# A change to a kernel

A Trainium2 kernel in Tile. Each change is traced through the code before it is run; then its result is given, and at the end why.

## The reference

~~~python
import math
import jax, jax.numpy as jnp
from jax import lax
import numpy as np
D_MODEL = 1024
BATCH = 1
SEQ = 1024
DEPTH = 1
HG_HEADS = 4
HG_DK = 128
HG_DV = 128
HG_WIDTH = HG_HEADS * HG_DK
HG_CHUNK = 64
DA_HEADS = 4
DA_DQK = 64
DA_DV = 2 * DA_DQK
DA_WIDTH = DA_HEADS * DA_DV
DA_QBLOCK = 128
ALIBI_MAX_BIAS = 8.0
D_FF = ((8 * D_MODEL // 3 + 255) // 256) * 256
N_BRANCH = 2
EPS = 1e-6
IN_SIZES = (HG_HEADS * HG_DK, HG_HEADS * HG_DK, HG_HEADS * HG_DV, HG_HEADS * HG_DV,
            DA_HEADS * 2 * DA_DQK, DA_HEADS * 2 * DA_DQK, DA_HEADS * DA_DV,
            N_BRANCH * D_MODEL)
D_IN = sum(IN_SIZES)
kernel_name = "hybrid_hgrn2_diffattn_gated_block"
def _split_points():
    return tuple(int(v) for v in np.cumsum(np.array(IN_SIZES))[:-1])
def rmsnorm(x, gain):
    xf = x.astype(jnp.float32)
    y = xf * lax.rsqrt(jnp.mean(xf * xf, axis=-1, keepdims=True) + EPS)
    return (y * gain.astype(jnp.float32)).astype(x.dtype)
def hgrn2_mix(q_raw, f_raw, i_raw, g_raw, lb, out_gain):
    B, S, _ = q_raw.shape
    f32 = jnp.float32
    lb = lb.astype(f32)
    z = f_raw.astype(f32)
    log_f = jnp.logaddexp(jnp.log(lb), jnp.log1p(-lb) + jax.nn.log_sigmoid(z))
    k = (1.0 - lb) * jax.nn.sigmoid(-z)
    q = jax.nn.silu(q_raw.astype(f32))
    v = i_raw.astype(f32)
    n = S // HG_CHUNK
    def to_chunks(t, d):
        return t.reshape(B, n, HG_CHUNK, HG_HEADS, d).transpose(1, 0, 3, 2, 4)
    causal = jnp.tril(jnp.ones((HG_CHUNK, HG_CHUNK), dtype=bool))
    def step(state, xs):
        qc, kc, vc, lfc = xs
        b = jnp.cumsum(lfc, axis=-2)
        rel = b[..., :, None, :] - b[..., None, :, :]
        decay = jnp.exp(jnp.where(causal[:, :, None], rel, -jnp.inf))
        scores = jnp.einsum('bhtd,bhtsd,bhsd->bhts', qc, decay, kc)
        o = jnp.einsum('bhts,bhse->bhte', scores, vc) + jnp.einsum('bhtd,bhde->bhte', qc * jnp.exp(b), state)
        b_last = b[..., -1:, :]
        new_state = jnp.exp(b_last[..., 0, :])[..., None] * state + jnp.einsum(
            'bhsd,bhse->bhde', kc * jnp.exp(b_last - b), vc)
        return new_state, o
    s0 = jnp.zeros((B, HG_HEADS, HG_DK, HG_DV), f32)
    _, o = lax.scan(step, s0, (to_chunks(q, HG_DK), to_chunks(k, HG_DK),
                               to_chunks(v, HG_DV), to_chunks(log_f, HG_DK)))
    o = o.transpose(1, 0, 3, 2, 4).reshape(B, S, HG_HEADS, HG_DV)
    g = jax.nn.silu(g_raw.astype(f32)).reshape(B, S, HG_HEADS, HG_DV)
    o = rmsnorm(o, out_gain) * g
    return o.reshape(B, S, HG_HEADS * HG_DV).astype(q_raw.dtype)
def diff_attention(q_raw, k_raw, v_raw, lam, lam_init, subln_gain):
    B, S, _ = q_raw.shape
    f32 = jnp.float32
    q = q_raw.reshape(B, S, DA_HEADS, 2, DA_DQK).transpose(0, 2, 3, 1, 4)
    k = k_raw.reshape(B, S, DA_HEADS, 2, DA_DQK).transpose(0, 2, 3, 1, 4)
    v = v_raw.reshape(B, S, DA_HEADS, DA_DV).transpose(0, 2, 1, 3)
    nb = S // DA_QBLOCK
    qb = q.reshape(B, DA_HEADS, 2, nb, DA_QBLOCK, DA_DQK).transpose(3, 0, 1, 2, 4, 5)
    slopes = jnp.exp2(-ALIBI_MAX_BIAS / DA_HEADS * jnp.arange(1, DA_HEADS + 1, dtype=f32))
    key_pos = jnp.arange(S)
    scale = 1.0 / math.sqrt(DA_DQK)
    def block(args):
        qblk, idx = args
        s = jnp.einsum('bhcqd,bhckd->bhcqk', qblk, k).astype(f32) * scale
        dist = (idx * DA_QBLOCK + jnp.arange(DA_QBLOCK))[:, None] - key_pos[None, :]
        alibi = slopes[:, None, None] * dist.astype(f32)[None]
        s = jnp.where(dist >= 0, s - alibi[None, :, None], -jnp.inf)
        p = jax.nn.softmax(s, axis=-1)
        p = p[:, :, 0] - lam * p[:, :, 1]
        return jnp.einsum('bhqk,bhke->bhqe', p.astype(v.dtype), v)
    o = lax.map(block, (qb, jnp.arange(nb)))
    o = o.transpose(1, 0, 3, 2, 4).reshape(B, S, DA_HEADS, DA_DV)
    o = rmsnorm(o, subln_gain) * (1.0 - lam_init)
    return o.reshape(B, S, DA_WIDTH).astype(q_raw.dtype)
def setup_inputs(seed: int = 0) -> dict:
    key = jax.random.key(seed)
    ks = jax.random.split(key, 20)
    nrm = jax.random.normal
    def w(k, shape, fan_in):
        return nrm(k, shape, jnp.float32) * fan_in ** -0.5
    def gain(k, shape):
        return 1.0 + 0.02 * nrm(k, shape, jnp.float32)
    return {
        "x": nrm(ks[0], (BATCH, SEQ, D_MODEL), jnp.float32),
        "lower_bounds": 0.1 * nrm(ks[1], (DEPTH, HG_WIDTH), jnp.float32),
        "norm_mix_pre": gain(ks[2], (DEPTH, D_MODEL)),
        "norm_mix_post": gain(ks[3], (DEPTH, D_MODEL)),
        "norm_ffn_pre": gain(ks[4], (DEPTH, D_MODEL)),
        "norm_ffn_post": gain(ks[5], (DEPTH, D_MODEL)),
        "w_in": w(ks[6], (DEPTH, D_MODEL, D_IN), D_MODEL),
        "hg_out_norm": gain(ks[7], (DEPTH, HG_DV)),
        "da_subln": gain(ks[8], (DEPTH, DA_DV)),
        "lambda_q1": 0.1 * nrm(ks[9], (DEPTH, DA_DQK), jnp.float32),
        "lambda_k1": 0.1 * nrm(ks[10], (DEPTH, DA_DQK), jnp.float32),
        "lambda_q2": 0.1 * nrm(ks[11], (DEPTH, DA_DQK), jnp.float32),
        "lambda_k2": 0.1 * nrm(ks[12], (DEPTH, DA_DQK), jnp.float32),
        "w_up_a": w(ks[13], (DEPTH, HG_WIDTH, D_MODEL), HG_WIDTH),
        "w_up_b": w(ks[14], (DEPTH, DA_WIDTH, D_MODEL), DA_WIDTH),
        "w_out": w(ks[15], (DEPTH, D_MODEL, D_MODEL), D_MODEL),
        "w_ffn_gate": w(ks[16], (DEPTH, D_MODEL, D_FF), D_MODEL),
        "w_ffn_up": w(ks[17], (DEPTH, D_MODEL, D_FF), D_MODEL),
        "w_ffn_down": w(ks[18], (DEPTH, D_FF, D_MODEL), D_FF),
    }
def reference(x, lower_bounds, norm_mix_pre, norm_mix_post, norm_ffn_pre, norm_ffn_post,
              w_in, hg_out_norm, da_subln, lambda_q1, lambda_k1, lambda_q2, lambda_k2,
              w_up_a, w_up_b, w_out, w_ffn_gate, w_ffn_up, w_ffn_down):
    f32 = jnp.float32
    lb_all = jnp.cumsum(jax.nn.softmax(lower_bounds.astype(f32), axis=0), axis=0)
    lb_all = lb_all - lb_all[0:1]
    split_pts = _split_points()
    for l in range(DEPTH):
        h = rmsnorm(x, norm_mix_pre[l])
        proj = jnp.einsum('bsd,de->bse', h, w_in[l])
        q_a, f_a, i_a, g_a, q_b, k_b, v_b, gate_raw = jnp.split(proj, split_pts, axis=-1)
        y_a = hgrn2_mix(q_a, f_a, i_a, g_a, lb_all[l], hg_out_norm[l])
        lam_init = 0.8 - 0.6 * math.exp(-0.3 * l)
        lam = (jnp.exp(jnp.sum(lambda_q1[l].astype(f32) * lambda_k1[l].astype(f32)))
               - jnp.exp(jnp.sum(lambda_q2[l].astype(f32) * lambda_k2[l].astype(f32))) + lam_init)
        y_b = diff_attention(q_b, k_b, v_b, lam, lam_init, da_subln[l])
        gate_a, gate_b = jnp.split(jax.nn.sigmoid(gate_raw), N_BRANCH, axis=-1)
        merged = (gate_a * jnp.einsum('bsc,cd->bsd', y_a, w_up_a[l])
                  + gate_b * jnp.einsum('bsc,cd->bsd', y_b, w_up_b[l]))
        mix = jnp.einsum('bsd,de->bse', merged, w_out[l])
        x = x + rmsnorm(mix, norm_mix_post[l])
        h = rmsnorm(x, norm_ffn_pre[l])
        ff = jax.nn.silu(jnp.einsum('bsd,df->bsf', h, w_ffn_gate[l])) * jnp.einsum('bsd,df->bsf', h, w_ffn_up[l])
        ff = jnp.einsum('bsf,fd->bsd', ff, w_ffn_down[l])
        x = x + rmsnorm(ff, norm_ffn_post[l])
    return x
_drawn_inputs = setup_inputs
def setup_inputs(seed=0):
    import zlib
    import numpy as np
    out = dict(_drawn_inputs(seed))
    spreads = {}
    factors = {'norm_mix_post': 3.636,
     'norm_ffn_pre': 3.454,
     'norm_ffn_post': 16.277,
     'hg_out_norm': 16.819,
     'da_subln': 12.644,
     'lambda_q1': 5.228,
     'lambda_k1': 8.0,
     'lambda_q2': 8.0,
     'lambda_k2': 8.0}
    for name, (base, spread) in spreads.items():
        noise = np.random.default_rng([zlib.crc32(name.encode()), seed]).standard_normal(out[name].shape)
        drawn = base * np.exp(spread * noise) if base else spread * noise
        out[name] = __import__('jax').numpy.asarray(drawn.astype(out[name].dtype))
    for name, factor in factors.items():
        out[name] = (out[name] * factor).astype(out[name].dtype)
    return out
~~~

## The kernel

This version passes the check below. Parts that the changes do not touch are left out, as marked.

~~~python
import math
from contextlib import ExitStack
from functools import partial
from itertools import chain
import concourse.bass as bass
import concourse.tile as tile
from concourse import mybir
from concourse._compat import with_exitstack
from concourse.masks import make_identity
F32 = mybir.dt.float32
F32R = mybir.dt.float32r
U8 = mybir.dt.uint8
AF = mybir.ActivationFunctionType
ALU = mybir.AluOpType
P = 128
S = 1024
D = 1024
KT = D // P
HALF = 512
NH = 4
DEPTH = 1
D_FF = 2816
NF = D_FF // P
EPS = 1e-6
LAM_INIT = 0.8 - 0.6 * math.exp(-0.3 * 0)
SLOPES = [2.0 ** (-8.0 / NH * (h + 1)) for h in range(NH)]
GATES = (1, 2, 3, 4, 6)
HG_RATIO = (0.9, 1.5, 0.9, 1.2)
AT_RATIO = (1.1, 0.85, 1.0, 1.0)
WARM = 13
ORDER = (1, 5, 6, 2, 7, 3, 4)
DOWN_ORDER = (1, 5, 6, 3, 7, 2, 4)
AHEAD = 3
WO_AHEAD = 2
LAG = 4
EARLY = 4
CHUNKS = 4
PAIRS = 2 * CHUNKS
ROWS = range(2 * PAIRS, NF)
STEPS = (2, 8, 32)
ON_DVE = (0, 1, 4)
NMASK = 1 + 3 * len(STEPS)
HG_YIELD = (3, 2, 3)
V_PRE, V_HG, V_DA, V_LB = 0, 8, 9, 10
NVEC = 10 + 4
@with_exitstack
def block_kernel(ctx, tc, xT, x_nat, vecs, gains, lams, masks, m0, w_proj, w_v, w_up, w_out, w_gu, w_down, out):
    nc = tc.nc
    pe, dve, act, pool, sp = nc.tensor, nc.vector, nc.scalar, nc.gpsimd, nc.sync
    const = ctx.enter_context(tc.tile_pool(name="const", bufs=1))
    small = ctx.enter_context(tc.tile_pool(name="small", bufs=3))
    ctx.enter_context(tc.tile_pool(name="pad", bufs=1, side="right")).tile([P, 8], F32, name="pad")
    old = ctx.enter_context(ExitStack())
    wp = old.enter_context(tc.tile_pool(name="wp", bufs=3, side="right"))
    hts = ctx.enter_context(ExitStack())
    actp = hts.enter_context(tc.tile_pool(name="actp", bufs=16, side="right"))
    mix = ctx.enter_context(ExitStack())
    gwp = mix.enter_context(tc.tile_pool(name="gwp", bufs=2, side="right"))
    smx = mix.enter_context(tc.tile_pool(name="smx", bufs=1, side="right"))
    att = ctx.enter_context(ExitStack())
    dram = ctx.enter_context(tc.tile_pool(name="dram", bufs=1, space=bass.MemoryType.DRAM))
    psg = ctx.enter_context(tc.tile_pool(name="psg", bufs=4, space=bass.MemoryType.PSUM))
    psm = ctx.enter_context(tc.tile_pool(name="psm", bufs=4, space=bass.MemoryType.PSUM))
    def gbank():
        return psg.tile([P, HALF], F32, name="gbank")
    def mbank():
        return psm.tile([P, HALF], F32, name="mbank")
    ident = const.tile([P, P], F32, name="ident")
    make_identity(nc, ident)
    ones = const.tile([P, P], F32, name="ones")
    dve.memset(ones, 1.0)
    ones_r = const.tile([P, P], F32R, name="ones_r")
    dve.tensor_copy(out=ones_r, in_=ones)
    mhalf = const.tile([P, 8], F32, name="mhalf")
    pool.memset(mhalf, -0.5)
    eps = const.tile([P, 1], F32, name="eps")
    dve.memset(eps, EPS)
    warm = mbank()
    for _ in range(WARM):
        pe.matmul(warm[:, :P], lhsT=ones, rhs=ones, start=True, stop=True)
    vec = const.tile([P, NVEC], F32, name="vec")
    sp.dma_start(out=vec, in_=vecs)
    mask = const.tile([P, NMASK, 64], U8, name="mask")
    lamv = gwp.tile([P, S], F32, name="gw")[:, :256].rearrange("p (n c) -> p n c", n=4)
    plan, raws, ws, used, hi_copies, pows = [], [], [], [0], [], []
    def fetch_w(n):
        while len(raws) < min(n, len(plan)):
            raw = wp.tile([P, 1024], F32, name="w_raw")
            sp.dma_start(out=raw, in_=plan[len(raws)])
            raws.append(raw)
    def split_w(n):
        fetch_w(n)
        while len(ws) < min(n, len(plan)):
            raw = raws[len(ws)]
            hi = wp.tile([P, 1024], F32R, name="w_hi")
            hi_copies.append(act.copy(out=hi, in_=raw))
            lo = wp.tile([P, 1024], F32R, name="w_lo")
            (dve if len(ws) in ON_DVE else pool).tensor_tensor(out=lo, in0=raw, in1=hi.bitcast(F32), op=ALU.subtract)
            ws.append((hi, lo))
    def next_w():
        i = used[0]
        used[0] += 1
        split_w(i + 2)
        fetch_w(i + 3)
        return [t.rearrange("p (k c) -> p k c", c=P) for t in ws[i]]
    def after(later, earlier, reason):
        dep = mybir.DependencyInfo(mybir.DependencyClass.NoSync, mybir.DependencyReason.DATA)
        tc.add_manual_dep(later.ins, earlier.ins.name, dep, reason=reason)
    def run(gen):
        for _ in gen:
            pass
    def weave(main, filler, ratio=1.0):
        owed = 0.0
        for weight in main:
            owed += weight * ratio
            while owed >= 1.0:
                owed -= 1.0
                next(filler, None)
    def products(banks, w, kts, rhs, first=True, last=True):
        hi, lo = w
        n = len(kts)
        for i, (kw, ka) in enumerate(kts):
            for b, ps in banks:
                pe.matmul(ps, lhsT=hi[:, kw, :], rhs=rhs(ka, b, 0), start=first and i == 0, stop=False)
                pe.matmul(ps, lhsT=hi[:, kw, :], rhs=rhs(ka, b, 1), start=False, stop=False)
            for b, ps in banks:
                pe.matmul(ps, lhsT=lo[:, kw, :], rhs=rhs(ka, b, 0), start=False, stop=last and i == n - 1)
    def rsqrt_mean(out, ss, count):
        w = ss.shape[-1]
        ms = small.tile([P, 8], F32, name="ms")
        dve.tensor_scalar(out=ms[:, :w], in0=ss, scalar1=1.0 / count, scalar2=EPS, op0=ALU.mult, op1=ALU.add)
        pows.append(pool.tensor_tensor(out=out, in0=ms[:, :w], in1=mhalf[:, :w], op=ALU.pow))
    def column_rstd(sqs, nt, out_nat, out_bc):
        exact = nt >= 4
        ps = mbank()
        for t in range(nt):
            for i, sq in enumerate(sqs):
                pe.matmul(ps[:, t:t + 1], lhsT=sq[:, t * P:(t + 1) * P], rhs=ones[:, 0:1],
                          start=i == 0, stop=i == len(sqs) - 1)
        yield 1
        rsqrt_mean(out_nat, ps[:, :nt], float(D))
        yield 0
        parts = [out_nat]
        if exact:
            hi = small.tile([P, 8], F32R, name="rhi")
            lo = small.tile([P, 8], F32, name="rlo")
            dve.tensor_copy(out=hi[:, :nt], in_=out_nat)
            dve.tensor_tensor(out=lo[:, :nt], in0=out_nat, in1=hi.bitcast(F32)[:, :nt], op=ALU.subtract)
            parts = [hi.bitcast(F32), lo]
        for b in range(0, nt, 4):
            w = min(4, nt - b)
            dgs = []
            for i, r in enumerate(parts):
                dg = smx.tile([P, 4, P], F32R if exact else F32, name=f"diag{i}", bufs=1)
# ... lines 155 to 159 left out
                )
                dgs.append(dg)
            yield 2
            pb = mbank()
            for i, dg in enumerate(dgs):
                pe.matmul(pb[:, :w * P], lhsT=ones_r if exact else ones, rhs=dg[:, :w, :].rearrange("p a b -> p (a b)"),
                          start=i == 0, stop=i == len(dgs) - 1)
            act.copy(out=out_bc[:, b * P:(b + w) * P], in_=pb[:, :w * P])
    plan += [w_proj[4], w_proj[0], w_v[0], w_v[1]]
    for h in range(NH):
        plan.append(w_proj[8 + h])
        if h + 1 < NH:
            plan += [w_proj[5 + h], w_proj[1 + h]]
        if h == 1:
            plan += [w_v[2], w_v[3]]
    gates = list(range(16))
    n_gates = [[], [], [], [], []]
    for h, n in enumerate(GATES):
        n_gates[h] = [gates.pop(0) for _ in range(n)]
    plan += [w_v[4], w_v[5]] + [w_proj[20 + i] for i in n_gates[0]]
    plan += [w_proj[12], w_proj[16]]
    for h in range(NH):
        plan.append(w_proj[20 + n_gates[h + 1][0]])
        if h == 0:
            plan += [w_v[6], w_v[7]]
        plan += [w_proj[20 + i] for i in n_gates[h + 1][1:]]
        if h + 1 < NH:
            plan += [w_proj[13 + h], w_proj[17 + h]]
    plan += [w_up[j] for j in range(KT)]
    def hrhs(kt, n, part):
        return hT[kt][n][:, part, :]
    proj_kts = [(k, k) for k in range(KT)]
    def project(idx, sink, bank=gbank):
        w = next_w()
        banks = [(n, bank()) for n in range(2)]
        for k in range(KT):
            products(banks, w, [(k, k)], hrhs, first=k == 0, last=k == KT - 1)
            if k == KT - 1:
                sink([ps for _, ps in banks])
            yield
    def values(pair, sink):
        pw = [next_w() for _ in range(2)]
        v = vp.tile([P, 8, 256], F32, name="v")
        sink(v)
        for t in range(8):
            ps = gbank()
            n, o = divmod(t * P, HALF)
            for kt in range(KT):
                hi, lo = (a.rearrange("p k c -> p (k c)").rearrange("p (k c) -> p k c", c=256)
                          for a in pw[kt // 4])
                a = hT[kt][n][:, :, o:o + P]
                pe.matmul(ps[:, :256], lhsT=a[:, 0, :], rhs=hi[:, kt % 4, :], start=kt == 0, stop=False)
                pe.matmul(ps[:, :256], lhsT=a[:, 0, :], rhs=lo[:, kt % 4, :], start=False, stop=False)
                pe.matmul(ps[:, :256], lhsT=a[:, 1, :], rhs=hi[:, kt % 4, :], start=False, stop=kt == KT - 1)
                if kt == 3:
                    yield
            act.activation(out=v[:, t, :], in_=ps[:, :256], func=AF.Copy, scale=rstd_n[:, t:t + 1])
            yield
    hT = [[None] * 2 for _ in range(KT)]
    rstd_n = const.tile([P, 8], F32, name="rstd_n")
    rstd_b = mix.enter_context(tc.tile_pool(name="rsp", bufs=1, side="right")).tile([P, S], F32, name="rstd_b")
    alibi = mix.enter_context(tc.tile_pool(name="alp", bufs=1, side="right")).tile([P, S], F32, name="alibi")
    vp = att.enter_context(tc.tile_pool(name="vp", bufs=2))
    vs = {}
    with tc.tile_pool(name="start", bufs=2) as start:
        sqs = start.tile([P, S], F32, name="sqs", bufs=1)
        xrs = []
        for kt in range(KT):
            if kt < 2:
                fetch_w(kt + 1)
            xr = start.tile([P, S], F32, name="xr", bufs=KT)
            sp.dma_start(out=xr, in_=xT[kt * P:(kt + 1) * P, :])
            xrs.append(xr)
            if kt == 0:
                split_w(1)
            elif kt == 1:
                split_w(2)
            g = vec[:, V_PRE + kt:V_PRE + kt + 1]
            for n in range(2):
                cs = slice(n * HALF, (n + 1) * HALF)
                t = actp.tile([P, 2, HALF], F32R, name="act")
                hT[kt][n] = t
                h_last = act.activation(out=t[:, 0, :], in_=xr[:, cs], func=AF.Copy, scale=g)
                l_last = dve.scalar_tensor_tensor(out=t[:, 1, :], in0=xr[:, cs], scalar=g,
                                                  in1=t.bitcast(F32)[:, 0, :], op0=ALU.mult, op1=ALU.subtract)
        fetch_w(3)
        sp.dma_start(out=lamv, in_=lams)
        f0_banks, q0_banks = [], []
        f0 = project(4, f0_banks.append)
        q0 = project(0, q0_banks.append, mbank)
        v0 = values(0, partial(vs.__setitem__, 0))
        for kt in range(KT):
            next(f0)
            next(q0)
            sq = sqs if kt == 0 else start.tile([P, S], F32, name="sq", bufs=3)
            after(act.activation(out=sq, in_=xrs[kt], func=AF.Square), h_last, "the squares follow the splits")
            if kt:
                after(dve.tensor_tensor(out=sqs, in0=sqs, in1=sq, op=ALU.add), l_last, "the squares follow the splits")
        run(f0)
        run(q0)
        next(v0)
        weave(column_rstd([sqs], 8, rstd_n, rstd_b), chain(["first"], v0))
    lb = const.tile([P, NH], F32, name="lb")
    om = const.tile([P, NH], F32, name="om")
    lbw = vec[:, V_LB:V_LB + NH]
    le = small.tile([P, NH], F32, name="le")
    lr = small.tile([P, NH], F32, name="lr")
    dve.tensor_tensor(out=le, in0=lbw, in1=lbw, op=ALU.subtract)
    act.activation(out=le, in_=le, func=AF.Exp)
    dve.reciprocal(out=lr, in_=le)
    dve.tensor_tensor(out=le, in0=le, in1=lr, op=ALU.mult)
    dve.tensor_tensor(out=lb, in0=le, in1=le, op=ALU.subtract)
    dve.tensor_scalar(out=om, in0=lb, scalar1=-1.0, scalar2=1.0, op0=ALU.mult, op1=ALU.add)
    dots = small.tile([P, 2], F32, name="dots")
    lprod = smx.tile([P, 2, 64], F32, name="lprod", bufs=1)
    dve.tensor_tensor(out=lprod, in0=lamv[:, 0::2, :], in1=lamv[:, 1::2, :], op=ALU.mult)
    dve.tensor_reduce(out=dots, in_=lprod, op=ALU.add, axis=mybir.AxisListType.X)
    act.activation(out=dots, in_=dots, func=AF.Exp)
    neglam = const.tile([P, 1], F32, name="neglam")
    dve.tensor_tensor(out=neglam, in0=dots[:, 1:2], in1=dots[:, 0:1], op=ALU.subtract)
    dve.tensor_scalar(out=neglam, in0=neglam, scalar1=-LAM_INIT, scalar2=None, op0=ALU.add)
    gda = const.tile([P, 1], F32, name="gda")
    dve.tensor_scalar(out=gda, in0=vec[:, V_DA:V_DA + 1], scalar1=1.0 - LAM_INIT, scalar2=None, op0=ALU.mult)
    def evac(out, banks, scale=None):
        for n, ps in enumerate(banks):
            cs = slice(n * HALF, (n + 1) * HALF)
            if scale is None:
                dve.tensor_tensor(out=out[:, cs], in0=ps, in1=rstd_b[:, cs], op=ALU.mult)
            else:
                dve.scalar_tensor_tensor(out=out[:, cs], in0=ps, scalar=scale, in1=rstd_b[:, cs],
                                         op0=ALU.mult, op1=ALU.mult)
    y_dram = [dram.tile([P, S], F32, name=f"y{i}") for i in range(8)]
    g_dram = [dram.tile([P, S], F32, name=f"g{i}") for i in range(16)]
    hgx = ExitStack()
    hg = hgx.enter_context(tc.tile_pool(name="hg", bufs=12))
    gp = hgx.enter_context(tc.tile_pool(name="gp", bufs=2))
    def work():
        return hg.tile([P, S], F32, name="hgw")
    def heads_out(o8, gate, gain, row):
        y = work() if gate is not None else at.tile([P, S], F32, name="atw")
        for n in range(2):
            pt = mbank()
            for t in range(4):
                pe.transpose(out=pt[:, t * P:(t + 1) * P], in_=o8[:, (n * 4 + t) * P:(n * 4 + t + 1) * P],
                             identity=ident)
            cs = slice(n * HALF, (n + 1) * HALF)
            if gate is not None:
                dve.scalar_tensor_tensor(out=y[:, cs], in0=pt, scalar=gain, in1=gate[:, cs],
                                         op0=ALU.mult, op1=ALU.mult)
            else:
                act.activation(out=y[:, cs], in_=pt, func=AF.Copy, scale=gain)
        sp.dma_start(out=y_dram[row], in_=y)
    hx = [{} for _ in range(NH)]
    def put_f(h, banks):
        z = work()
        evac(z, banks)
        f = work()
        act.activation(out=f, in_=z, func=AF.Sigmoid)
        k = work()
        act.activation(out=k, in_=z, func=AF.Sigmoid, scale=-1.0)
        dve.tensor_scalar(out=f, in0=f, scalar1=om[:, h:h + 1], scalar2=lb[:, h:h + 1], op0=ALU.mult, op1=ALU.add)
        dve.tensor_scalar(out=k, in0=k, scalar1=om[:, h:h + 1], scalar2=None, op0=ALU.mult)
        hx[h]["f"], hx[h]["k"] = f, k
    def put_silu(h, name, banks):
        z = work()
        evac(z, banks)
        s = work()
        act.activation(out=s, in_=z, func=AF.Sigmoid)
        dve.tensor_tensor(out=s, in0=s, in1=z, op=ALU.mult)
        hx[h][name] = s
    def hgrn(h, v, vo):
# ... lines 331 to 334 left out
        def block_scores(g, put):
            for t in range(0, 8, 2):
                ps = mbank()[:, :6 * 64].rearrange("p (t i w) -> p t i w", t=2, w=64)
                for i in range(2):
                    pe.matmul(ps[:, i, :, :], lhsT=k[:, (t + i) * P:(t + i + 1) * P],
                              rhs=g[:, :, (t + i) * 64:(t + i + 1) * 64], start=True, stop=True)
                put(t, ps)
        def keep(t, data, c, mi):
            dst = sc3[:, t:t + 2, :].rearrange("p t (b two c) -> p t b two c", two=2, c=c)[:, :, :, 1, :]
            m = mask[:, mi, :].rearrange("p (b c) -> p b c", c=c)
            dve.copy_predicated(out=dst, mask=m[:, None, :, :].broadcast_to([P, 2, P // (2 * c), c]),
                                data=data.rearrange("p t (b c) -> p t b c", c=c))
        g = gp.tile([P, 3, S // 2], F32, name="g")
        q2, k2, f2 = (a.rearrange("p (b two) -> p b two", two=2) for a in (q, k, f))
        act.copy(out=g[:, 0:2, :], in_=q.rearrange("p (b two) -> p two b", two=2))
        dve.tensor_tensor(out=q, in0=q, in1=f, op=ALU.mult)
        act.copy(out=g[:, 2, :], in_=q2[:, :, 1])
        yield 1
        def put_first(t, ps):
            dve.tensor_tensor(out=sc3[:, t:t + 2, :].rearrange("p t (b two) -> p t two b", two=2),
                              in0=ps[:, :, 0:2, :], in1=ident.rearrange("p (b two) -> p two b", two=2)[:, None, :, :]
                              .broadcast_to([P, 2, 2, 64]), op=ALU.mult)
            keep(t, ps[:, :, 2, :], 1, 0)
# ... lines 358 to 364 left out
        for si, c in enumerate(STEPS):
# ... lines 366 to 368 left out
            g = gp.tile([P, 3, S // 2], F32, name="g")
# ... lines 370 to 377 left out
            def put(t, ps):
                keep(t, ps[:, :, 0, :], c, 3 * si + 1)
                keep(t, ps[:, :, 1, :], 2 * c, 3 * si + 2)
                keep(t, ps[:, :, 2, :], 2 * c, 3 * si + 3)
# ... lines 382 to 422 left out
        ss = small.tile([P, 8], F32, name="ss")
        rs = small.tile([P, 8], F32, name="rs")
        po = [mbank() for _ in range(2)]
        junk = smx.tile([P, P], F32, name="junk", bufs=2)
# ... lines 427 to 441 left out
    def aw(dt):
        return at.tile([P, S], dt, name="atw")
    ax = [{} for _ in range(NH)]
    def put_q(h, banks):
        zq = aw(F32)
        evac(zq, banks, scale=1.0 / (8.0 * SLOPES[h]))
        qs = []
        for c in range(2):
            t = aw(F32R)
            r, x = slice(c * 64, c * 64 + 64), slice(64 - c * 64, 128 - c * 64)
            act.copy(out=t[r], in_=zq[r])
            dve.tensor_tensor(out=t[x], in0=zq[r], in1=t.bitcast(F32)[r], op=ALU.subtract)
            qs.append(t)
        ax[h]["q"] = qs
# ... lines 456 to 468 left out
    def attn(h, v, vo):
        qs, ks = ax[h]["q"], ax[h]["k"]
        o = at.tile([P, S], F32, name="ato", bufs=1)
        ss = small.tile([P, 8], F32, name="ss")
        rs = small.tile([P, 8], F32, name="rs")
        st = {}
        def scores(i):
            L = (i + 1) * P
            ps_, sums = [], []
            for c in range(2):
                s = sm.tile([P, S], F32, name="s")
                mx = small.tile([P, 2], F32, name="mx")
# ... lines 481 to 492 left out
                nm = small.tile([P, 1], F32, name="nm")
# ... lines 494 to 496 left out
                sm_ = small.tile([P, 1], F32, name=f"sum{c}")
# ... lines 498 to 500 left out
            r1 = small.tile([P, 1], F32, name="r1")
            dve.reciprocal(out=r1, in_=sums[0])
            rho = small.tile([P, 1], F32, name="rho")
# ... lines 504 to 511 left out
        for i in range(8):
# ... lines 513 to 516 left out
            pT = sm.tile([P, S], F32, name="pT", bufs=1)
# ... lines 518 to 530 left out
            junk = smx.tile([P, P], F32, name="junk", bufs=2)
# ... lines 532 to 538 left out
    def gate_proj(i):
        def sink(b):
            t = gwp.tile([P, S], F32, name="gw")
            evac(t, b)
            sp.dma_start(out=g_dram[i], in_=t)
        return project(20 + i, sink)
# ... lines 545 to 547 left out
    maskf = gwp.tile([P, S], F32, name="gw")[:, :NMASK * 64].rearrange("p (l t) -> p l t", t=64)
    sp.dma_start(out=maskf, in_=masks)
    after(pool.tensor_copy(out=mask, in_=maskf), pows[0], "the masks are used after the statistics")
    sp.dma_start(out=alibi, in_=m0)
# ... lines 552 to 564 left out
    at = att.enter_context(tc.tile_pool(name="at", bufs=10, reuse_waits="tile"))
    sm = att.enter_context(tc.tile_pool(name="sm", bufs=4, reuse_waits="tile"))
    run(project(12, partial(put_q, 0)))
    run(project(16, partial(put_k, 0)))
    def split(dst, src, eng=pool):
        copied = act.copy(out=dst[:, 0], in_=src)
        eng.tensor_tensor(out=dst[:, 1], in0=src, in1=dst.bitcast(F32)[:, 0], op=ALU.subtract)
        return copied
    slots = []
    def more_slots(n, side="left"):
        slots.append(ctx.enter_context(tc.tile_pool(name=f"slots{len(slots)}", bufs=n, side=side, reuse_waits="tile")))
    def slot(p):
        return slots[p].tile([P, 4 * S], F32, name="slot")
    def cuts(s, width, lo=0, hi=4 * S):
        return [s[:, o:o + width] for o in range(lo, hi, width)]
    def two(a):
        return a.bitcast(F32R).rearrange("p (two c) -> p two c", two=2)
    class Ring:
        def __init__(self, parts):
            self.parts, self.i = list(parts), 0
        def take(self):
            self.i += 1
            return self.parts[(self.i - 1) % len(self.parts)]
    class Cutter:
        def __init__(self, width, pools):
            self.width, self.parts, self.pools = width, [], Ring(pools)
        def take(self):
            if not self.parts:
                self.parts = cuts(slot(self.pools.take()), self.width)
            return self.parts.pop(0)
    yT = []
    def load_y():
        for i in range(8):
            yr = tmp.take()
            sp.dma_start(out=yr, in_=y_dram[i])
            row = []
            for n in range(2):
                t = two(y_cut.take())
                split(t, yr[:, n * HALF:(n + 1) * HALF], dve)
                row.append(t)
                yield
            yT.append(row)
# ... lines 607 to 633 left out
    def put_wo(eng):
        raw = tmp.take()
        sp.dma_start(out=raw, in_=w_out[len(wo)])
        t = two(w_cut.take())
        act.copy(out=t[:, 0], in_=raw)
        lo = eng.tensor_tensor(out=t[:, 1], in0=raw, in1=t.bitcast(F32)[:, 0], op=ALU.subtract)
        if len(wo) >= WO_AHEAD and eng is dve:
            after(lo, m_last, "the merged branches go first")
        wo.append(t)
    up_a = [(k, k) for k in range(4)]
    up_b = [(k, k) for k in range(4, 8)]
    mT = []
    for j in range(KT):
        w = next_w()
        gs = []
        for br in range(2):
            g = tmp.take()
            sp.dma_start(out=g, in_=g_dram[br * 8 + j])
            act.activation(out=g, in_=g, func=AF.Sigmoid)
            gs.append(g)
        for br, kts in enumerate((up_a, up_b)):
            banks = [(n, gbank()) for n in range(2)]
            products(banks, w, kts, lambda k, n, part: yT[k][n][:, part, :])
            for n, ps in banks:
                cs = slice(n * HALF, (n + 1) * HALF)
                dve.tensor_tensor(out=gs[br][:, cs], in0=gs[br][:, cs], in1=ps, op=ALU.mult)
        row = []
        for n in range(2):
            cs = slice(n * HALF, (n + 1) * HALF)
            dve.tensor_tensor(out=gs[0][:, cs], in0=gs[0][:, cs], in1=gs[1][:, cs], op=ALU.add)
            t = two(m_cuts[n].take())
            act.copy(out=t[:, 0], in_=gs[0][:, cs])
            m_last = (dve if j == KT - 1 else pool).tensor_tensor(out=t[:, 1], in0=gs[0][:, cs],
                                                                  in1=t.bitcast(F32)[:, 0], op=ALU.subtract)
            row.append(t)
        mT.append(row)
        if j >= KT - WO_AHEAD:
            put_wo(pool)
    for k in range(WO_AHEAD, KT):
        put_wo(dve if k % 2 else pool)
    old.close()
    x2_dram = [dram.tile([P, S], F32, name=f"x2_{t}") for t in range(8)]
    T = {}
    def new_T(i, p):
        T[i] = slot(p).bitcast(F32R).rearrange("p (two k c) -> p two k c", two=2, k=4)
# ... lines 679 to 681 left out
    hl_more = ctx.enter_context(tc.tile_pool(name="hl_more", bufs=2, side="right", reuse_waits="tile"))
    x_h = cuts(slot(2), S)
    x_ring, h_ring = Ring(x_h[:2]), Ring(x_h[2:])
    ag, gpost, gpre, raw0 = cuts(slot(2), S)
    for i, g in enumerate((gpost, gpre)):
        sp.dma_start(out=g, in_=gains[i])
    hf = Cutter(S, [0, 1])
    def rstd(ss):
        ms = small.tile([P, 1], F32, name="ms1")
        if ss.shape[-1] == 2:
            dve.scalar_tensor_tensor(out=ms, in0=ss[:, 0:1], scalar=ss[:, 1:2], in1=eps, op0=ALU.add, op1=ALU.add)
        else:
            dve.tensor_tensor(out=ms, in0=ss, in1=eps, op=ALU.add)
        r = small.tile([P, 1], F32, name="r1")
        pool.tensor_tensor(out=r, in0=ms, in1=mhalf[:, 0:1], op=ALU.pow)
        return r
    xs, hs, fs = {}, {}, {}
    def load_x(t):
        if t < 8:
            xs[t] = x_ring.take()
            sp.dma_start(out=xs[t], in_=x_nat[t * P:(t + 1) * P, :])
    def residual(t, banks):
        x = xs.pop(t)
        h = h_ring.take()
        ss = small.tile([P, 2], F32, name="ss2")
        for d, ps in enumerate(banks):
            cs = slice(d * HALF, (d + 1) * HALF)
            act.activation(out=h[:, cs], in_=ps, func=AF.Square, scale=1.0 / 32.0, accum_out=ss[:, d:d + 1])
            dve.tensor_tensor(out=ag[:, cs], in0=ps, in1=gpost[:, cs], op=ALU.mult)
        r = rstd(ss)
        yield
        dve.scalar_tensor_tensor(out=x, in0=ag, scalar=r, in1=x, op0=ALU.mult, op1=ALU.add)
        sp.dma_start(out=x2_dram[t], in_=x)
        s2 = small.tile([P, 1], F32, name="ss1")
        act.activation(out=ag, in_=x, func=AF.Square, scale=1.0 / 32.0, accum_out=s2)
        dve.tensor_tensor(out=h, in0=x, in1=gpre, op=ALU.mult)
        r = rstd(s2)
        for d in range(2):
            cs = slice(d * HALF, (d + 1) * HALF)
            act.activation(out=h[:, cs], in_=h[:, cs], func=AF.Copy, scale=r)
        hs[t] = h
    def four(a):
        return a.rearrange("p (k c) -> p k c", c=P)
    def put_T(i, b, src, eng):
        blk = slice(b * P, (b + 1) * P)
        t = T[i]
        act.copy(out=t[:, 0, :, blk], in_=four(src))
        eng.tensor_tensor(out=t[:, 1, :, blk], in0=four(src),
                          in1=t.bitcast(F32)[:, 0, :, blk], op=ALU.subtract)
    def transposed(t):
        h, b = hs.pop(t), t % 4
        f = fs[t] = hf.take().rearrange("p (two c) -> p two c", two=2)
        pts = []
        for g in range(2):
            pt = mbank()
            for k in range(4):
                o = (4 * g + k) * P
                pe.transpose(out=pt[:, k * P:(k + 1) * P], in_=h[:, o:o + P], identity=ident)
            pts.append(pt)
        if t < 4:
            for g, pt in enumerate(pts):
                act.copy(out=f[:, g, :], in_=pt)
                put_T(1 + g, b, f[:, g, :], dve)
            return
        a = fs[b]
        act.copy(out=f[:, 1, :], in_=pts[1])
        dve.tensor_tensor(out=f[:, 0, :], in0=pts[0], in1=a[:, 0, :], op=ALU.subtract)
        dve.tensor_tensor(out=a[:, 0, :], in0=pts[1], in1=f[:, 0, :], op=ALU.subtract)
        put_T(5, b, f[:, 0, :], dve)
        dve.tensor_tensor(out=a[:, 1, :], in0=a[:, 1, :], in1=a[:, 0, :], op=ALU.subtract)
        dve.tensor_tensor(out=f[:, 0, :], in0=f[:, 1, :], in1=pts[0], op=ALU.subtract)
    def out_mults(ps, k, t, d):
        m, w = mT[k][t // 4], wo[k]
        a, c = slice(t % 4 * P, t % 4 * P + P), slice(d * HALF, (d + 1) * HALF)
        pe.matmul(ps, lhsT=m[:, 0, a], rhs=w[:, 0, c], start=k == 0, stop=False)
        pe.matmul(ps, lhsT=m[:, 0, a], rhs=w[:, 1, c], start=False, stop=False)
        pe.matmul(ps, lhsT=m[:, 1, a], rhs=w[:, 0, c], start=False, stop=k == KT - 1)
    due = []
    def tick():
        for e in due:
            e[1] -= 1
        while due and due[0][1] <= 0:
            transposed(due.pop(0)[0])
    prep_eng = [dve]
    raw_ring, hl_ring, sum_ring = Ring([raw0]), Ring([hl_more.tile([P, S], F32, name="hl") for _ in range(2)]), Ring([])
    def load_raw(src, ring=raw_ring):
        t = ring.take()
        sp.dma_start(out=t, in_=src)
        return t
    class Unit:
        def __init__(self, src_a, src_b):
            self.src, self.raw, self.s, self.hl = (src_a, src_b), [None, None], {}, {}
        def part(self, r):
            if self.raw[r] is None:
                self.raw[r] = load_raw(self.src[r])
            return self.raw[r]
        def quarter(self, r, c):
            return self.part(r)[:, c * HALF:(c + 1) * HALF]
        def sum(self, a, b, op):
            t = sum_ring.take()
            dve.tensor_tensor(out=t, in0=a, in1=b, op=op)
            return t
        def prep(self, i):
            if i in self.hl:
                return
            q = self.quarter
            if i == 1:
                src = q(0, 0)
            elif i == 2:
                src = q(0, 1)
            elif i == 4:
                src = q(1, 1)
            elif i == 5:
                src = self.s[5] = self.sum(q(1, 0), q(1, 1), ALU.add)
            elif i == 6:
                src = self.s[6] = self.sum(self.s[5], q(0, 0), ALU.subtract)
            elif i == 7:
                src = self.sum(q(0, 0), q(1, 0), ALU.subtract)
            else:
                src = self.sum(q(0, 1), self.s[6], ALU.subtract)
            t = two(hl_ring.take())
            split(t, src, prep_eng[0])
            self.hl[i] = t
    t2_dram = [[dram.tile([P, 2, HALF], F32, name=f"t2_{p}_{i}") for i in range(8)] for p in range(NF // 2)]
    ff, ev = {}, Ring([])
    class GateUp(Unit):
        def __init__(self, f):
            super().__init__(w_gu[2 * f], w_gu[2 * f + 1])
            self.f, self.e = f, {}
        def product(self, i):
            e = self.e
            self.prep(i)
            if i in (1, 5):
                e["X" if i == 1 else "Z"] = gbank() if i == 1 else mbank()
            ps = mbank() if i == 2 else e["Z" if i in (5, 3) else "X"]
            on = i not in (1, 5, 2)
            hl, t = self.hl[i], T[i]
            for c in range(4):
                w = slice(c * P, (c + 1) * P)
                pe.matmul(ps, lhsT=hl[:, 0, w], rhs=t[:, 0, c, :], start=not on and c == 0, stop=False,
                          skip_group_check=on)
                pe.matmul(ps, lhsT=hl[:, 0, w], rhs=t[:, 1, c, :], start=False, stop=False, skip_group_check=on)
                pe.matmul(ps, lhsT=hl[:, 1, w], rhs=t[:, 0, c, :], start=False, stop=c == 3, skip_group_check=on)
            self.hl[i] = True
            if i in (1, 5, 6):
                e[i] = ev.take()
                act.copy(out=e[i], in_=ps)
            elif i == 2:
                dve.tensor_tensor(out=e[1], in0=e[1], in1=ps, op=ALU.add)
                act.activation(out=e[1], in_=e[1], func=AF.Silu)
            elif i == 7:
                dve.tensor_tensor(out=e[5], in0=e[5], in1=ps, op=ALU.add)
            elif i == 3:
                dve.tensor_tensor(out=e[6], in0=e[6], in1=ps, op=ALU.add)
                act.activation(out=e[6], in_=e[6], func=AF.Silu)
            else:
                dve.tensor_tensor(out=e[1], in0=e[1], in1=ps, op=ALU.mult)
            self.done = getattr(self, "done", 0) + 1
# ... lines 840 to 842 left out
    def pair_sums(p):
        (f11, f12), (f21, f22) = ff.pop(2 * p), ff.pop(2 * p + 1)
        def put(i, src, eng):
            t = two(st_ring.take())
            split(t, src, eng)
            sp.dma_start(out=t2_dram[p][i], in_=t.bitcast(F32))
        if p >= PAIRS:
            for i, src in enumerate((f11, f12, f21, f22)):
# ... lines 851 to 855 left out
        yield
        dve.tensor_tensor(out=t1, in0=f12, in1=f11, op=ALU.subtract)
        put(5, t1, dve)
        yield
        dve.tensor_tensor(out=t2, in0=f22, in1=t1, op=ALU.subtract)
        put(6, t2, dve)
        yield
        put(2, f21, dve)
        yield
        dve.tensor_tensor(out=f12, in0=f22, in1=f12, op=ALU.subtract)
        put(7, f12, dve)
        yield
        put(3, f22, dve)
        yield
        dve.tensor_tensor(out=f21, in0=f21, in1=t2, op=ALU.subtract)
        put(4, f21, dve)
        yield
    units = [GateUp(f) for f in range(NF)]
    load_x(0)
    load_x(1)
    lefts = [gbank() for _ in range(4)]
    for k in range(KT):
        for t in range(4):
            out_mults(lefts[t], k, t, 0)
    for t in range(8):
        if t == 4:
            new_T(5, 1)
        ps = [lefts[t] if t < 4 else gbank(), mbank()]
        for k in range(KT):
            for d in range(2 if t >= 4 else 1):
                out_mults(ps[-1] if t < 4 else ps[d], k, t, 1 if t < 4 else d)
            if k % (4 if t < 4 else 2) == (3 if t < 4 else 1):
                tick()
        rest = residual(t, ps)
        next(rest)
        if t == 7:
            for i in (6, 3, 7):
                new_T(i, 0)
            raw_ring.parts = cuts(slot(1), S)
            hl_ring.parts += cuts(slot(1), S)
            mixed = slot(1)
            sum_ring.parts = cuts(mixed, HALF, 0, 3 * HALF)
            ev.parts = cuts(mixed, HALF, 3 * HALF) + cuts(slot(2), HALF)
            units[1].prep(1)
            units[1].prep(2)
        run(rest)
        load_x(t + 2)
        due.append([t, LAG - (t >= 4)])
        if t == 6:
            units[0].prep(1)
            units[0].prep(2)
    def late_T():
        while due:
            tick()
            yield
        for i, n, g in ((6, 0, 0), (3, 1, 1), (7, 1, 0), (4, 0, 1)):
            if i == 4:
                new_T(4, 2)
            for b in range(4):
                put_T(i, b, fs[b + 4 * n][:, g, :], pool if b == 1 else dve)
                if b % 2:
                    yield
    seq = [(u, i) for u in range(EARLY) for i in (1, 2)]
    for u in range(EARLY):
        seq += [(u, 5)] + [(u - 1, 4)] * (u > 0) + [(u, i) for i in (6, 3, 7)]
    seq += [(EARLY, 1), (EARLY - 1, 4)] + [(EARLY, i) for i in ORDER[1:]]
# ... lines 922 to 925 left out
    def fetch_T2(n):
        while len(T2) < min(n, len(order2)):
            c, i = order2[len(T2)]
            ts = []
            for p in (2 * c, 2 * c + 1):
                t = two(f4.take())
                sp.dma_start(out=t.bitcast(F32), in_=t2_dram[p][i])
                ts.append(t)
            T2.append(ts)
    class Down(Unit):
        def __init__(self, p):
            super().__init__(w_down[2 * p], w_down[2 * p + 1])
        def quarter(self, r, c):
            return self.part(c)[:, r * HALF:(r + 1) * HALF]
    downs = [Down(p) for p in range(PAIRS)]
    lates, side = late_T(), []
    preps = [(units[u], i, x) for x, (u, i) in enumerate(seq)]
    preps += [(downs[2 * c + q], i, len(seq) + x) for x, (c, i) in enumerate(order2) for q in range(2)]
    def prepare(x):
        while preps and preps[0][2] <= x:
            unit, i, _ = preps.pop(0)
            unit.prep(i)
    for x, (u, i) in enumerate(seq):
        prepare(min(x + (2 if x < 2 * EARLY else AHEAD), len(seq) + 1))
        if x == 4 * EARLY:
            prep_eng[0] = pool
        if x < 2 * EARLY and i == 2:
            units[u].raw = [None, None]
        if side and next(side[0], "end") == "end":
            side.pop(0)
        units[u].product(i)
        if lates and next(lates, "end") == "end":
            lates = None
            more = slot(0)
            st_ring = Ring(cuts(more, S, 0, 3 * S))
            ft = cuts(more, HALF, 3 * S)
            f4 = Cutter(S, [1, 0, 0, 0, 0, 0])
        if u % 2 and u in ff:
            side.append(pair_sums(u // 2))
        if x == len(seq) - 14:
            fetch_T2(2)
    acc = cuts(slot(0), S) + cuts(slot(1), S)
    fetch_T2(4)
    GOES = {1: [(0, 0)], 2: [(0, 0)], 6: [(0, 1)], 3: [(0, 1)], 5: [(0, 1), (1, 1)], 7: [(1, 1)], 4: [(1, 0)]}
    keep_x, begun = {}, set()
    def down(x):
# ... lines 972 to 974 left out
        for m in range(4):
            if i == 1:
                keep_x[m] = gbank()
            ps = keep_x[m] if i == 1 or on else mbank()
            b = slice(m * P, (m + 1) * P)
            for q in range(2):
# ... lines 981 to 1027 left out
    def load_x2(t):
        if t < 8:
            xs[t] = x_ring.take()
            sp.dma_start(out=xs[t], in_=x2_dram[t])
    load_x2(0)
    load_x2(1)
    for t in range(8):
        a, x = acc[t], xs.pop(t)
        b = slice(t % 4 * P, t % 4 * P + P)
        ss = small.tile([P, 2], F32, name="ss2")
        ag = ag_ring.take()
# ... lines 1039 to 1055 left out
_INS = ["xT", "x_nat", "vecs", "gains", "lams", "masks", "m0", "w_proj", "w_v", "w_up", "w_out", "w_gu", "w_down"]
# ... lines 1057 to 1059 left out
    def chunks(w):
        k, c = w.shape
        return w.reshape(k // P, P, c // P, P).transpose(2, 1, 0, 3).reshape(c // P, P, k)
    def cols(v):
        return v.reshape(-1, P).T
# ... lines 1065 to 1096 left out
def kernel(**inputs):
# ... lines 1098 to 1102 left out
    args = [nc.dram_tensor(n, arrays[n].shape, mybir.dt.from_np(arrays[n].dtype), kind="ExternalInput").ap()
            for n in _INS]
    args.append(nc.dram_tensor("out", (S, D), F32, kind="ExternalOutput").ap())
# ... lines 1106 to 1110 left out
~~~

## The check

Each version is built for the chip and then run in the instruction-level simulator with its race detector on. The run must end, and the outputs must be finite and agree with the reference within bounds. A version can fail by a data race, a semaphore race, a deadlock, NaN or inf, wrong values, a read of memory that it has not written, or a refusal by the build. The simulator fills memory that was never written with NaN and refuses most reads of bytes that still belong to an earlier tile. Tile gives a tile its slot at its first write; tiles of one tag take their slots in the order in which the code first writes them, while other ready work may be reordered; a deadlock over slots is found when the kernel is built.

## Change 1, to the kernel above

~~~diff
--- before.py
+++ after.py
@@ -27,18 +27,18 @@
 GATES = (1, 2, 3, 4, 6)
 HG_RATIO = (0.9, 1.5, 0.9, 1.2)
 AT_RATIO = (1.1, 0.85, 1.0, 1.0)
-WARM = 13
+WARM = 11
 ORDER = (1, 5, 6, 2, 7, 3, 4)
 DOWN_ORDER = (1, 5, 6, 3, 7, 2, 4)
 AHEAD = 3
 WO_AHEAD = 2
-LAG = 4
+LAG = (10.8, 12.2, 8.2, 8.2, 10.9)
 EARLY = 4
 CHUNKS = 4
 PAIRS = 2 * CHUNKS
 ROWS = range(2 * PAIRS, NF)
 STEPS = (2, 8, 32)
-ON_DVE = (0, 1, 4)
+ON_DVE = (3, 4)
 NMASK = 1 + 3 * len(STEPS)
 HG_YIELD = (3, 2, 3)
 V_PRE, V_HG, V_DA, V_LB = 0, 8, 9, 10
@@ -97,6 +97,16 @@
             lo = wp.tile([P, 1024], F32R, name="w_lo")
             (dve if len(ws) in ON_DVE else pool).tensor_tensor(out=lo, in0=raw, in1=hi.bitcast(F32), op=ALU.subtract)
             ws.append((hi, lo))
+    first_k, other_k = slice(0, 2 * P), slice(2 * P, D)
+    def load_piece(i, cs):
+        if len(raws) <= i:
+            raws.append(wp.tile([P, 1024], F32, name="w_raw"))
+            ws.append([wp.tile([P, 1024], F32R, name=n) for n in ("w_hi", "w_lo")])
+        sp.dma_start(out=raws[i][:, cs], in_=plan[i][:, cs])
+    def split_piece(i, cs):
+        hi, lo = ws[i]
+        act.copy(out=hi[:, cs], in_=raws[i][:, cs])
+        dve.tensor_tensor(out=lo[:, cs], in0=raws[i][:, cs], in1=hi.bitcast(F32)[:, cs], op=ALU.subtract)
     def next_w():
         i = used[0]
         used[0] += 1
@@ -225,15 +235,21 @@
         sqs = start.tile([P, S], F32, name="sqs", bufs=1)
         xrs = []
         for kt in range(KT):
-            if kt < 2:
-                fetch_w(kt + 1)
             xr = start.tile([P, S], F32, name="xr", bufs=KT)
-            sp.dma_start(out=xr, in_=xT[kt * P:(kt + 1) * P, :])
             xrs.append(xr)
             if kt == 0:
-                split_w(1)
-            elif kt == 1:
-                split_w(2)
+                load_piece(0, first_k)
+                for n in range(2):
+                    cs = slice(n * HALF, (n + 1) * HALF)
+                    sp.dma_start(out=xr[:, cs], in_=xT[kt * P:(kt + 1) * P, cs])
+                load_piece(1, first_k)
+                split_piece(0, first_k)
+            else:
+                sp.dma_start(out=xr, in_=xT[kt * P:(kt + 1) * P, :])
+            if 1 <= kt <= 2:
+                load_piece(kt - 1, other_k)
+            if 2 <= kt <= 3:
+                split_piece(kt - 2, other_k)
             g = vec[:, V_PRE + kt:V_PRE + kt + 1]
             for n in range(2):
                 cs = slice(n * HALF, (n + 1) * HALF)
@@ -242,6 +258,8 @@
                 h_last = act.activation(out=t[:, 0, :], in_=xr[:, cs], func=AF.Copy, scale=g)
                 l_last = dve.scalar_tensor_tensor(out=t[:, 1, :], in0=xr[:, cs], scalar=g,
                                                   in1=t.bitcast(F32)[:, 0, :], op0=ALU.mult, op1=ALU.subtract)
+            if kt == 0:
+                split_piece(1, first_k)
         fetch_w(3)
         sp.dma_start(out=lamv, in_=lams)
         f0_banks, q0_banks = [], []
@@ -700,20 +718,23 @@
         if t < 8:
             xs[t] = x_ring.take()
             sp.dma_start(out=xs[t], in_=x_nat[t * P:(t + 1) * P, :])
+    def squares(junk, ss, ps):
+        act.activation(out=junk[:, 0:ps.shape[-1]], in_=ps, func=AF.Square, scale=1.0 / 32.0, accum_out=ss)
     def residual(t, banks):
         x = xs.pop(t)
         h = h_ring.take()
-        ss = small.tile([P, 2], F32, name="ss2")
+        ss = left_ss[:, 2 * t:2 * t + 2] if t < 4 else small.tile([P, 2], F32, name="ss2")
         for d, ps in enumerate(banks):
             cs = slice(d * HALF, (d + 1) * HALF)
-            act.activation(out=h[:, cs], in_=ps, func=AF.Square, scale=1.0 / 32.0, accum_out=ss[:, d:d + 1])
+            if t >= 4 or d:
+                squares(raw0 if t < 4 else h, ss[:, d:d + 1], ps)
             dve.tensor_tensor(out=ag[:, cs], in0=ps, in1=gpost[:, cs], op=ALU.mult)
         r = rstd(ss)
         yield
         dve.scalar_tensor_tensor(out=x, in0=ag, scalar=r, in1=x, op0=ALU.mult, op1=ALU.add)
         sp.dma_start(out=x2_dram[t], in_=x)
         s2 = small.tile([P, 1], F32, name="ss1")
-        act.activation(out=ag, in_=x, func=AF.Square, scale=1.0 / 32.0, accum_out=s2)
+        squares(raw0 if t < 6 else ag, s2, x)
         dve.tensor_tensor(out=h, in0=x, in1=gpre, op=ALU.mult)
         r = rstd(s2)
         for d in range(2):
@@ -741,7 +762,6 @@
         if t < 4:
             for g, pt in enumerate(pts):
                 act.copy(out=f[:, g, :], in_=pt)
-                put_T(1 + g, b, f[:, g, :], dve)
             return
         a = fs[b]
         act.copy(out=f[:, 1, :], in_=pts[1])
@@ -757,9 +777,9 @@
         pe.matmul(ps, lhsT=m[:, 0, a], rhs=w[:, 1, c], start=False, stop=False)
         pe.matmul(ps, lhsT=m[:, 1, a], rhs=w[:, 0, c], start=False, stop=k == KT - 1)
     due = []
-    def tick():
+    def tick(us):
         for e in due:
-            e[1] -= 1
+            e[1] -= us
         while due and due[0][1] <= 0:
             transposed(due.pop(0)[0])
     prep_eng = [dve]
@@ -877,6 +897,9 @@
     for k in range(KT):
         for t in range(4):
             out_mults(lefts[t], k, t, 0)
+    left_ss = small.tile([P, 8], F32, name="ss")
+    for t in range(4):
+        squares(raw0, left_ss[:, 2 * t:2 * t + 1], lefts[t])
     for t in range(8):
         if t == 4:
             new_T(5, 1)
@@ -884,8 +907,10 @@
         for k in range(KT):
             for d in range(2 if t >= 4 else 1):
                 out_mults(ps[-1] if t < 4 else ps[d], k, t, 1 if t < 4 else d)
-            if k % (4 if t < 4 else 2) == (3 if t < 4 else 1):
-                tick()
+            tick(0.68 if t < 4 else 1.36)
+            if t >= 4 and k == 1:
+                for g in range(2):
+                    put_T(1 + g, t - 4, fs[t - 4][:, g, :], dve)
         rest = residual(t, ps)
         next(rest)
         if t == 7:
@@ -900,13 +925,13 @@
             units[1].prep(2)
         run(rest)
         load_x(t + 2)
-        due.append([t, LAG - (t >= 4)])
+        due.append([t, LAG[t // 2 if t < 7 else 4]])
         if t == 6:
             units[0].prep(1)
             units[0].prep(2)
     def late_T():
         while due:
-            tick()
+            tick(2.73)
             yield
         for i, n, g in ((6, 0, 0), (3, 1, 1), (7, 1, 0), (4, 0, 1)):
             if i == 4:
~~~

### Trace

1. The hunks, in order.
- Constants: `WARM` 11; `LAG` becomes a 5-tuple; `ON_DVE` becomes (3, 4).
- `load_piece`/`split_piece`: tags w_raw, w_hi, w_lo; columns 0:256 and 256:1024 of weights 0 and 1.
- The start loop loads and splits weights 0 and 1 by pieces; xr 0 arrives as two halves.
- `squares`: Square with a junk output; `left_ss` [P,8] under tag ss; raw0 becomes junk space.
- `transposed` loses `put_T(1 + g, ...)`; the main loop gains it at `t >= 4 and k == 1`.
- `tick(us)` subtracts microseconds, now after every k; `due.append` indexes the tuple; `late_T` ticks by 2.73.

2. Weights 0 and 1: is every byte written before it is read? At kt=0, `load_piece(0, first_k)` creates raw 0, hi 0 and lo 0 and fills raw columns 0:256. `load_piece(1, first_k)` does the same for weight 1. `split_piece(0, first_k)` follows at kt=0, and `split_piece(1, first_k)` closes that trip. kt=1 loads 256:1024 of weight 0; kt=2 loads those of weight 1 and splits weight 0's remainder; kt=3 splits weight 1's remainder. All 1024 columns of both hi and lo are written before `project(4, ...)`, in the k-major layout `next_w` rearranges. `hi.bitcast(F32)[:, cs]` reads just the columns the ACT copy wrote.

3. Do the counters agree? After the loop `raws` and `ws` hold 2 entries, so `fetch_w(3)` loads `plan[2]`. The first `next_w` calls `split_w(2)`, which does nothing, and the second splits index 2. The first writes per tag run 0, 1, 2 within `bufs=3`. A fourth w_raw waits for raw 0's readers, which all precede it. `ws[i]` is now a list instead of a tuple, and `next_w` only iterates it.

4. `hi_copies` no longer receives the copies of weights 0 and 1. No printed line reads that list. A reader in left-out lines cannot be judged, and its use would bear on the order given by manual edges.

5. xr 0: `sp.dma_start(out=xr[:, cs], in_=xT[kt * P:(kt + 1) * P, cs])` for n=0 and 1 covers all 1024 columns before the activation reads `xr[:, cs]`. Other kt use one DMA. The dependency tracking supplies the waits.

6. `squares` and `left_ss`: is each sum column written before `rstd`? The loop before t=0 writes columns 0, 2, 4, 6 from `lefts[t]`, after all `out_mults` on those banks. In `residual` with t<4, d=1 writes column 2t+1 and d=0 is skipped. The slice passed on has width 2, so `rstd` takes its two-column branch. For t>=4 a fresh ss2 receives both columns, as `if t >= 4 or d` holds. No printed later line takes tag ss. The ACT read of `lefts[t]` and the later DVE read share a PSUM bank; Tile serialises same-bank accesses by two engines.

7. raw0 as junk: does it clobber a weight? It is a cut of the slot that also holds ag and the gains; its first weight load is `units[0].prep(1)` at the end of t=6. Junk writes stop with `squares(raw0 if t < 6 else ag, s2, x)` at t=5. A junk of [P,1024] takes 512 or 1024 columns through `0:ps.shape[-1]`. The raw load therefore comes after the last junk write, and its write-after-write wait is tracked.

8. h has two cuts, so `residual(t)` overwrites the h of t-2. Is `transposed(t-2)` always written first? By hand:
- t=0 appends [0, 10.8]. t=1 takes 8×0.68=5.44, leaving 5.36. In t=2, 15 ticks total 10.2 and leave 0.6; the 16th gives -0.08, so `transposed(0)` runs at k=7 of t=2, before `residual(2)`.
- Entry 1 likewise fires at k=7 of t=3.
- Entry 2: 12.2-5.44=6.76 after t=3; five ticks of 1.36 total 6.8, so it fires at k=4 of t=4.
- Entry 3: 12.2-10.88=1.32 after t=4; it fires at k=0 of t=5, before `residual(5)`.
- Entry 4 (8.2): six ticks 8.16, the seventh fires at k=6 of t=5. Entry 5 fires at k=6 of t=6 and entry 6 (index 3, 8.2) at k=6 of t=7.
- Entry 7 (index 4, 10.9): 4×2.73=10.92, the fourth `late_T` call.
Every h is consumed before its cut is retaken, and the smallest margin, 0.04, is far above rounding error.

9. The moved `put_T(1 + g, t - 4, fs[t - 4][:, g, :], dve)`: does fs exist, and is it still unmodified? At t=4..7 it needs fs 0..3, which appear at t=2 k=7, t=3 k=7, t=4 k=4 and t=5 k=0. The tightest is fs[2], needed at t=6; fs[3] is needed at t=7. `transposed(4)` rewrites fs[0] at t=5 k=6, after its put at t=4 k=1; the pairs 5, 6, 7 trail likewise. Blocks 0..3 of T[1] and T[2] are complete at t=7, before the product loop.

10. Does the later first write of T[1] and T[2] upset slot order? Their `new_T` lines are left out. Among printed slot writes, fs 0..3's slot comes first as before, and the next, fs 4..7's slot and T[5], are written at t=5 k=6, still after T[1] and T[2] at t=4. The relative order against those tiles is unchanged.

11. mbank, bufs=4: t=5 now has its accumulator, two tiles of `transposed(3)` at k=0 and two of `transposed(4)` at k=6. Can the fifth tile wait for ever? The first pair is released by the two `act.copy` calls into f, needing no later PE work. Even if the fifth had to await the accumulator, the k=7 matmuls are not first writes and may be scheduled ahead, after which `residual(5)` frees it. Accumulator and transposes occupy separate banks, so no start flag disturbs a sum.

12. `late_T` is one call longer, ticks being x=0..3. T[5] ends at x=3 and is read at x=8. T[6] is written after x=4,5 and read at x=9; T[3] after x=6,7 and read at x=10; T[7] after x=8,9 and read at x=11; T[4] after x=10,11 and read at x=13. `lates` ends at x=12, before `pair_sums` needs `st_ring` after (1,4). The ev cut in `slot(2)` is first written at the sixth take, x=9, ahead of T[4] in both versions.

13. No fault is met on printed lines. The riskiest new access is the reuse of h under microsecond lags, closed by `due[0][1] <= 0` firing at k=7 of t=2 and t=3. Some doubt stays on `hi_copies` and the unseen slot lines. The forecast is that the version passes.

Verdict before the run: it passes the check (chance of passing: 83 in 100).

### Result

The version passed the check. It also gave the right result on a Trainium2 chip.

## Why change 1 passed

A near version gave wrong values:

~~~text
output 0 (1, 1024, 1024): relative error 6.885e-01 (under 2e-2 is asked for); farthest at (0, 6, 1003): -55.58787536621094 for 49.11219787597656
~~~

From that version to this one:

~~~diff
--- before.py
+++ after.py
@@ -33,5 +33,5 @@
 AHEAD = 3
 WO_AHEAD = 2
-LAG = (11.5, 8.2, 10.9)
+LAG = (10.8, 12.2, 8.2, 8.2, 10.9)
 EARLY = 4
 CHUNKS = 4
@@ -926,5 +926,5 @@
         run(rest)
         load_x(t + 2)
-        due.append([t, LAG[0 if t < 4 else 1 if t < 7 else 2]])
+        due.append([t, LAG[t // 2 if t < 7 else 4]])
         if t == 6:
             units[0].prep(1)
~~~

The tightest place is the two-cut ring `h_ring = Ring(x_h[2:])`: `residual(t)` takes the cut that `residual(t-2)` filled, so `transposed(t-2)` must be written first. Tile orders a read and a write of the same bytes as the code writes them; a read written after the overwrite is ordered but gets the new data.

In the passing version entry 0 starts at 10.8. Eight ticks of 0.68 in t=1 leave 5.36, seven in t=2 leave 0.6, and the eighth gives -0.08, so `transposed(0)` is written before `residual(2)`. Entry 1 fires likewise at k=7 of t=3. The lines `LAG[t // 2 if t < 7 else 4]` and the 10.8 keep this.

In the near version both start at 11.5. Entry 0 still has 0.62 after t=2, so `residual(2)` first executes `dve.tensor_tensor(out=h, in0=x, in1=gpre, op=ALU.mult)` into block 0's cut. `transposed(0)` at k=0 of t=3 then reads block 2's rows. Entry 1 fires at k=0 of t=4, after `residual(3)`. Entries 2 and 3 still fire in time, at k=4 of t=4 and k=0 of t=5.

The message fits: finite wrong values, farthest in row 6, inside block 0. It does not name the cut; block 1's error is not separately shown. The rule comes from the code.

The trace in hindsight. Step 8 decided it, counting each entry against the reuse of h.

Step 8 is false in "the smallest margin, 0.04": entry 7 fires with 4×2.73=10.92 against 10.9, a margin of 0.02. The margin that guards h is 0.08, for entries 0 and 1.

Step 9 is false in "The tightest is fs[2]": fs[2] is made at k=4 of t=4 and used at k=1 of t=6, 13 k-steps later. fs[0] (t=2 k=7 to t=4 k=1) and fs[1] have 10.

Steps 4 and 10 rested on left-out lines, any reader of `hi_copies` and the `new_T` lines for T[1] and T[2]. The pass settles that neither broke this run.

To carry over. Where a delay counter decides in which loop trip a buffer's reader is written, count its ticks against the trip in which a small ring reuses that buffer; a reader written after the overwrite gives finite wrong values.
